# A change to a kernel

A Trainium2 kernel in raw Bass. Each change is traced through the code before it is run; then its result is given, and at the end why.

## The inputs

From the reference program:

~~~python
D_MODEL = 2048
BATCH = 1
SEQ = 256
DEPTH = 2
N_META = 16
CONF_W = 1024
CONF_K = 31
SC_W = 1024
SC_K = 3
AB_SIZES = (CONF_W, CONF_W, SC_W, SC_W, SC_W)
AB_IN = sum(AB_SIZES)
GLA_HEADS = 4
GLA_DK = 128
GLA_DV = 256
GLA_QK = GLA_HEADS * GLA_DK
GLA_V = GLA_HEADS * GLA_DV
GLA_RANK = 16
GLA_GATE_NORM = 16.0
GLA_CHUNK = 64
GLA_SIZES = (GLA_QK, GLA_QK, GLA_V, GLA_V, GLA_RANK)
RW_HEADS = 16
RW_N = 64
RW_W = RW_HEADS * RW_N
RW_DECAY_RANK = 64
RW_A_RANK = 64
RW_G_RANK = 128
RW_SIZES = (RW_W, RW_W, RW_W, RW_DECAY_RANK, RW_A_RANK, RW_G_RANK)
GLA_COLS = sum(GLA_SIZES)
RW_COLS = sum(RW_SIZES)
CD_IN = GLA_COLS + RW_COLS
RW_GN_EPS = 64e-5
D_FF = 5632
FFN_K = 3
EPS = 1e-6
LN_EPS = 1e-5
N_EVEN = (DEPTH + 1) // 2
N_ODD = DEPTH // 2
_first_inputs = first_inputs
_narrow_inputs = first_inputs
DEPTH_2 = 1
BRANCH_WIDTH = 1024
N_BRANCH = 3
A_HEADS = 8
A_KEY = 128
A_VAL = BRANCH_WIDTH // A_HEADS
A_FDIM = A_HEADS * A_KEY
A_CHUNK = 64
B_HEADS = 8
B_CONV = 4
def setup_inputs(seed=0):
    out = dict(first_inputs(seed))
    for name, value in second_inputs(seed + 1).items():
        if name != "x":
            out[name + "_2"] = value
    return out
def setup_inputs(seed=0):
    import zlib
    import numpy as np
    out = dict(_drawn_inputs(seed))
    spreads = {}
    factors = {'ssd_d_2': 64.0}
    for name, (base, spread) in spreads.items():
        noise = np.random.default_rng([zlib.crc32(name.encode()), seed]).standard_normal(out[name].shape)
        drawn = base * np.exp(spread * noise) if base else spread * noise
        out[name] = jnp.asarray(drawn.astype(out[name].dtype))
    for name, factor in factors.items():
        out[name] = (out[name] * factor).astype(out[name].dtype)
    return out
~~~

## The kernel

This version passes the check below. Parts that the changes do not touch are left out, as marked.

~~~python
import numpy as np
import concourse.bass as bass
from concourse import mybir
F32 = mybir.dt.float32
F32R = mybir.dt.float32r
I32 = mybir.dt.int32
ALU = mybir.AluOpType
ACT = mybir.ActivationFunctionType
P = 128
D = 2048
DK = D // P
META, SEQ = 16, 256
T = META + SEQ
TILES = [(0, META), (META, P), (META + P, P)]
CW = 1024 // P
CONF_K, SC_K, FFN_K, CONV_K = 31, 3, 3, 4
D_FF = 5632
FF = D_FF // P
FH = FF // 2
# ... lines 20 to 38 left out
VOFF, NROWS = {}, 0
# ... lines 40 to 43 left out
def order(*names):
    return {name: n + 1 for n, name in enumerate(names)}
class Phase:
    def __init__(self, n, jobs):
        self.n, self.jobs, self.base = n, jobs, 0
# ... lines 49 to 53 left out
def plan(a):
    def tiles(ap, first, per, kt=DK):
        view = ap.rearrange("(k p) n -> p k n", p=P)[:, 0:kt, :]
        return [(kt, P, lambda i, u=u: columns(view, first, i, per, u)) for u in range(per)]
    ab, cd, w2 = a["ab_w_in"][0], a["cd_w_in"][0], a["w_in_2"][0]
    ph = {}
    ph["ab_gate"] = Phase(2, tiles(ab, 1024, 4))
    ph["ab_val"] = Phase(2, tiles(ab, 0, 4))
    ph["ab_s"] = Phase(2, tiles(ab, 2048, 4) + tiles(ab, 3072, 4) + tiles(ab, 4096, 4))
    ph["ab_out"] = Phase(4, tiles(a["ab_w_out"][0], 0, 4))
    def ffn(layer):
        for f in range(2):
            up = a["ffn_w_up"][layer]
            val, gate = tiles(up, f * FH * P, 2), tiles(up, D_FF + f * FH * P, 2)
            ph[f"up{layer}{f}"] = Phase(FH // 2, [gate[0], val[0], gate[1], val[1]])
            down = a["ffn_w_down"][layer].rearrange("(k p) n -> p k n", p=P)
            half = FH // 2
            jobs = []
            for u in range(2):
                for part in range(2):
                    k0 = f * FH + part * half
# ... lines 75 to 78 left out
    ph["gla"] = Phase(6, tiles(cd, 0, 4))
    ph["glr"] = Phase(1, [(DK, META, lambda i: cdv[:, :, GLA_GLR:GLA_COLS])])
    ph["rw"] = Phase(6, tiles(cd, GLA_COLS, 4))
    ph["rw_low"] = Phase(1, tiles(cd, GLA_COLS + 24 * P, 2))
    ph["cd_out"] = Phase(4, tiles(a["cd_w_out"][0], 0, 4))
    ffn(1)
    w2v = w2.rearrange("(k p) n -> p k n", p=P)
    ph["in_a"] = Phase(8, tiles(w2, 0, 4))
# ... lines 87 to 91 left out
    jobs = []
# ... lines 93 to 98 left out
    base, behind = 0, [p.parts for p in ph.values()]
# ... lines 100 to 107 left out
def build(nc, a, out, stop=None):
    ph = plan(a)
# ... lines 110 to 122 left out
    x_hi, x_off = place("x_hi", [P, DK, T], F32R)
    x_lo, _ = place("x_lo", [P, DK, T], F32R)
    work2, _ = place("work2", [P, 2 * DK * T], F32, x_off)
    vec, _ = place("vec", [P, NROWS])
    ident, _ = place("ident", [P, P])
    ones, _ = place("ones", [P, P])
# ... lines 129 to 142 left out
    arena, arena_off = place("arena", [P, 18432])
    act_hi, _ = place("act_hi", [P, 24 * SEQ], F32R, arena_off)
    act_lo, _ = place("act_lo", [P, 24 * SEQ], F32R, arena_off + 4 * 24 * SEQ)
    ps = nc.alloc_psum_tensor("ps", [P, 8, 512], F32)
    def view(buf, first, *shape):
        n = 1
        for s in shape:
            n *= s
        v = buf[:, first:first + n]
        if len(shape) == 1:
            return v
        names = "abcd"[:len(shape)]
        return v.rearrange(f"p ({' '.join(names)}) -> p {' '.join(names)}", **dict(zip(names, shape)))
    def col(name, tile=0):
        first = VOFF[name]
        if isinstance(tile, int):
            return vec[:, first + tile:first + tile + 1]
        return vec[:, first:][:, bass.ds(tile, 1)]
    def cols(name, n, tile=0):
        return vec[:, VOFF[name] + tile:VOFF[name] + tile + n]
    sem = nc.alloc_semaphore
    loaded = [sem(f"loaded{r}") for r in range(RING)]
    rounded = sem("rounded")
    split = sem("split")
    multiplied = sem("multiplied")
    drained = [sem(f"drained{b}") for b in range(2)]
    met = sem("met")
# ... lines 170 to 177 stand in the diff
    seg_made = sem("seg_made")
    padded = sem("padded")
    out_turned, out_kept, out_stored = sem("out_turned"), [sem(f"out_kept{b}") for b in range(2)], sem("out_stored")
    gates_made, products_made, tile_summed = sem("gates_made"), sem("products_made"), [sem(f"tile_summed{b}") for b in range(2)]
    def trio(name):
        return sem(f"{name}_vector"), sem(f"{name}_scalar"), sem(f"{name}_tensor")
    def meet(eng, name):
        eng.drain().then_inc(met, 1)
        eng.wait_ge(met, 4 * MEETINGS[name])
# ... lines 187 to 195 stand in the diff
            for v, (u, k0, kt) in enumerate(p.parts):
                j, w, src = p.base + v, p.jobs[u][1], p.jobs[u][2]
                sp.wait_ge(split, i * n + (j + 1))
                settle(sp)
                sp.dma_start(raw[:, j % RING, 0:kt, 0:w], src(i)[:, k0:k0 + kt, :]).then_inc(loaded[j % RING], 16)
# ... lines 201 to 205 left out
    def round_part(act, p, i, v, kt):
# ... lines 207 to 209 left out
        nc.scalar.activation(w_hi[:, j % SLOTS, 0:kt], raw[:, j % RING, 0:kt], ACT.Copy).then_inc(rounded, 1)
    def split_part(dve, p, i, v, kt):
        j = p.base + v
        dve.wait_ge(rounded, i * len(p.parts) + (j + 1))
        nc.vector.tensor_tensor(w_lo[:, j % SLOTS, 0:kt], raw[:, j % RING, 0:kt],
                                w_hi[:, j % SLOTS, 0:kt].bitcast(F32), ALU.subtract).then_inc(split, 1)
    def run_phase(eng, p, work, prepare, last=False):
        def body(i, on):
            for v, (u, k0, _) in enumerate(p.parts):
                if on or v + AHEAD < len(p.parts):
                    prepare(eng, p, i, v + AHEAD, p.ahead[v])
                if k0 and work is not None:
                    work(i, u)
        n = p.n - 1 if last else p.n
        if n == 1:
            body(0, True)
        elif n > 1:
            with eng.Fori(0, n) as i:
                body(i, True)
        if last:
            body(p.n - 1, False)
    def result_ready(eng, p, i, u):
        eng.wait_ge(multiplied, i * len(p.parts) + (p.base + 2 * u + 2 + SLOTS))
    def multiply_job(pe, p, i, u, acc, moving, kt, w, start, stop):
        for v in (2 * u, 2 * u + 1):
            j, (_, k0, n) = p.base + v, p.parts[v]
            pe.wait_ge(split, i * len(p.parts) + (j + RING + 1))
            for k in range(n):
                mh, ml = moving(k0 + k)
                first, end = start and k0 + k == 0, stop and k0 + k == kt - 1
# ... lines 240 to 244 left out
    for name, p in ph.items():
        per = len(p.jobs) // 2 if name.startswith("down") else 0 if name == "out" else len(p.jobs)
# ... lines 247 to 250 left out
    def bank_free(pe, name, i, u):
        first, per = results[name]
        pe.wait_ge(drained[bank(name, u)], i * (per // 2) + ((first + u) // 2 + 1))
    def result_out(eng, name, i, u):
        first, per = results[name]
        eng.wait_ge(drained[bank(name, u)], i * (per // 2) + ((first + u) // 2 + 2))
    def phases_out(eng, name):
# ... lines 258 to 270 stand in the diff
            with pe.Fori(0, p.n) as i:
                body(i)
    def tile_of(buf, first, i, per):
        if isinstance(i, int):
            return buf[:, first + per * i]
        return buf[:, first:][:, bass.ds(i * per, 1)].rearrange("p a t -> p (a t)")
    def keep_results(act, name, to):
        p = ph[name]
        def work(i, u):
            result_ready(act, p, i, u)
            w, dst = p.jobs[u][1], to(i, u)
            nc.scalar.activation(dst, ps[0:w, bank(name, u), 0:dst.shape[-1]], ACT.Copy).then_inc(drained[bank(name, u)], 1)
        run_phase(act, p, work, round_part)
    def add_residual(dve, name):
        p = ph[name]
        def work(i, u):
            result_ready(dve, p, i, u)
# ... lines 288 to 317 stand in the diff
        for g in range(4):
            for k in range(4 * g, 4 * g + 4):
# ... lines 320 to 330 stand in the diff
    f_gate, f_val = view(arena, FT0, 2, T), view(arena, FT0 + 2 * T, 2, T)
    f_act, f_hid = view(arena, FT0 + 4 * T, 2, T), view(arena, FT0 + 6 * T, 2, T)
    def ffn_tap(layer, f, t, is_gate, i, s):
        return col("ffn_dw", i * 2 + ((layer * FFN_K + t) * 2 * FF + is_gate * FF + f * FH + s))
    def ffn_scalar(act, layer, f):
        name, n0 = f"up{layer}{f}", (2 * layer + f) * FH
        p = ph[name]
        def high(i, s):
            act.wait_ge(hid_made, i * 2 + (n0 + s + 1))
            nc.scalar.activation(tile_of(hid_hi, s, i, 2), f_hid[:, s], ACT.Copy).then_inc(hid_hi_made, 1)
        def work(i, u):
            s, is_gate = u // 2, 1 - u % 2
            if u == 2:
                high(i, 0)
            result_ready(act, p, i, u)
            nc.scalar.activation((f_gate if is_gate else f_val)[:, s], ps[:, bank(name, u), 0:T], ACT.Copy,
                                 scale=ffn_tap(layer, f, 2, is_gate, i, s)).then_inc(hid_tap, 1)
            if not is_gate:
                result_out(act, name, i, u - 1)
                nc.scalar.activation(f_act[:, s], f_gate[:, s], ACT.Silu).then_inc(hid_silu, 1)
# ... lines 351 to 357 stand in the diff
        def low(i, s):
            dve.wait_ge(hid_hi_made, i * 2 + (n0 + s + 1))
            nc.vector.tensor_tensor(tile_of(hid_lo, s, i, 2), f_hid[:, s], tile_of(hid_hi, s, i, 2).bitcast(F32),
                                    ALU.subtract).then_inc(hid_lo_made, 1)
        def work(i, u):
            s, is_gate = u // 2, 1 - u % 2
            if u == 2:
                low(i, 0)
            dst, acc = (f_gate if is_gate else f_val), ps[:, bank(name, u), 0:T]
            dve.wait_ge(hid_tap, i * 4 + (2 * n0 + u + 1))
            for back in (1, 2):
                mm = nc.vector.scalar_tensor_tensor(out=dst[:, s, back:T], in0=acc[:, 0:T - back],
                                                    scalar=ffn_tap(layer, f, 2 - back, is_gate, i, s),
                                                    in1=dst[:, s, back:T], op0=ALU.mult, op1=ALU.add)
                if back == 1:
                    dve.drain()
            mm.then_inc(drained[bank(name, u)], 1)
            if not is_gate:
                dve.drain()
                dve.wait_ge(hid_silu, i * 2 + (n0 + s + 1))
                nc.vector.tensor_tensor(f_hid[:, s], f_act[:, s], f_val[:, s], ALU.mult).then_inc(hid_made, 1)
            if u == 3:
                dve.drain()
                low(i, 1)
# ... lines 382 to 384 left out
        def add(i, u):
            if u % 2:
                result_ready(dve, p2, i, u)
                t = tile_of(h, u // 2, i, 2)
# ... lines 389 to 395 stand in the diff
        with pe.Fori(0, p.n) as i:
            for u, (kt, w, _) in enumerate(p.jobs):
# ... lines 398 to 400 left out
                multiply_job(pe, p, i, u, ps[:, bank(name, u // 2), 0:T],
                             lambda k: (hid_hi[:, part * half + k, :], hid_lo[:, part * half + k, :]),
                             kt, w, part == 0, part == 1)
    ab_sig, ab_sb, ab_sc = view(arena, 0, CW, T), view(arena, 2176, CW, T), view(arena, 4352, CW, T)
# ... lines 405 to 410 stand in the diff
    AB_T = order("sums", "squares")
    def ab_in_scalar(act):
        p = ph["ab_gate"]
        def gate(i, u):
            result_ready(act, p, i, u)
            nc.scalar.activation(tile_of(ab_sig, u, i, 4), ps[:, bank("ab_gate", u), 0:T],
                                 ACT.Sigmoid).then_inc(drained[bank("ab_gate", u)], 1)
# ... lines 418 to 420 left out
        def keep(i, u):
            if u < 8:
                result_ready(act, p2, i, u)
                nc.scalar.activation(tile_of(ab_sb if u < 4 else ab_sc, u % 4, i, 4), ps[:, bank("ab_s", u), 0:T],
                                     ACT.Copy).then_inc(drained[bank("ab_s", u)], 1)
        run_phase(act, p2, keep, round_part)
    def ab_in_vector(dve):
# ... lines 428 to 430 left out
        def gated(i, u):
            result_ready(dve, p, i, u)
            nc.vector.tensor_tensor(tile_of(ab_a, u, i, 4)[:, CONF_K - 1:], ps[:, bank("ab_val", u), 0:T],
                                    tile_of(ab_sig, u, i, 4), ALU.mult).then_inc(drained[bank("ab_val", u)], 1)
        run_phase(dve, p, gated, split_part)
        p2 = ph["ab_s"]
        def conv(i, u):
            if u >= 8:
                result_ready(dve, p2, i, u)
# ... lines 440 to 448 stand in the diff
                    nc.vector.tensor_scalar(dst, src[:, 0:T], wt, col("ab_conf_dw_b", i * 4 + tile), ALU.mult, ALU.add)
                else:
# ... lines 451 to 456 stand in the diff
                wt, dst = col("ab_sc_dw", t * CW + k), ab_sig[:, k]
                if t == 0:
                    nc.vector.tensor_scalar(dst, ab_s[:, k, 0:T], wt, None, ALU.mult)
# ... lines 460 to 469 left out
        nc.vector.tensor_tensor(ab_conv, ab_conv, mean, ALU.subtract).then_inc(ab_v, 1)
# ... lines 471 to 474 left out
        nc.vector.tensor_tensor(ab_conv, ab_conv, rstd, ALU.mult).then_inc(ab_v, 1)
        dve.wait_ge(ab_act, AB_S["a_hi"])
        nc.vector.tensor_tensor(x_lo[:, 0:CW], ab_conv, x_hi[:, 0:CW].bitcast(F32), ALU.subtract)
    def ab_scalar(act):
        act.wait_ge(ab_v, AB_V["s_made"])
        nc.scalar.activation(x_hi[:, CW:DK], ab_sb, ACT.Copy).then_inc(ab_act, 1)
        act.wait_ge(ab_t, AB_T["sums"])
        nc.scalar.activation(ps[:, 4, 0:T], ps[:, 2, 0:T], ACT.Copy, scale=1.0 / 1024).then_inc(ab_act, 1)
        act.wait_ge(ab_v, AB_V["centred"])
        nc.scalar.activation(ab_sc, ab_conv, ACT.Square).then_inc(ab_act, 1)
        act.wait_ge(ab_t, AB_T["squares"])
# ... lines 486 to 646 left out
    def gla_end_scalar(act):
        act.drain()
        sq = view(arena, 8976, CW, T)
        nc.scalar.activation(sq, o_gla, ACT.Square).then_inc(gle_s, 1)
# ... lines 651 to 654 left out
    def gla_end_tensor(pe):
        sq = view(arena, 8976, CW, T)
# ... lines 657 to 661 left out
    ZW = T + 1
    zr = view(arena, 0, 26, ZW)
    zt = zr[:, :, 1:ZW]
# ... lines 665 to 679 left out
    r_gin, r_gh = view(work2, 3072, NH, P), view(work2, 3584, NH, P)
# ... lines 681 to 688 stand in the diff
    RW_V = order("staged", "keys", "cum", "bonus", "ready",
                 *tile_stages([("p1", "m"), ("q2",), ("q4",), ("y4",), ("y8",), ("z1",), ("t32",), ("fe",)], ("z1", "t32")),
                 *[f"s{c}" for c in range(1, 9)], "end")
# ... lines 692 to 696 left out
    rwf_v, rwf_s, rwf_t = trio("rwf")
# ... lines 698 to 714 stand in the diff
        dve.wait_ge(seg_made, 2)
# ... lines 716 to 718 left out
        with dve.Fori(0, 8 // NP) as q:
# ... lines 720 to 744 left out
            dve.wait_ge(rw_s, S + RW_S["norm"])
# ... lines 746 to 844 left out
    def rw_scalar(act):
        with act.Fori(0, 8 // NP) as q:
# ... lines 847 to 872 left out
            for tt, (t0, n) in enumerate(TILES):
# ... lines 874 to 897 left out
                first, chunks = (0, 1) if tt == 0 else (4 * tt - 3, 4 if tt == 1 else 3)
# ... lines 899 to 1026 left out
    def rw_end_vector(dve):
        y, sq = zt[:, 8:16], view(arena, 7104, CW, T)
# ... lines 1029 to 1043 left out
    def rw_end_scalar(act):
        y, sq = zt[:, 8:16], view(arena, 7104, CW, T)
# ... lines 1046 to 1051 left out
    def rw_end_tensor(pe):
        y, sq = zt[:, 8:16], view(arena, 7104, CW, T)
# ... lines 1054 to 1069 left out
    S2 = SEQ
    TOKT = S2 // P
    def in_keep(act, name, to, c0=0):
# ... lines 1073 to 1261 left out
    lru_v, lru_s, lru_t = trio("lru")
    LRU_V = order("log_a", "ratio", "scanned")
    LRU_S = order("lambda", "gates", "a", "root", "silu")
# ... lines 1265 to 1271 stand in the diff
        dve.wait_ge(lru_s, LRU_S["lambda"])
        log1p_vector(dve, l_lam[:, 0], l_lam[:, 1], l_lam[:, 2], l_lam[:, 3])
# ... lines 1274 to 1280 left out
        nc.vector.tensor_tensor(l_r, l_r, l_lam[:, 3].unsqueeze(2).to_broadcast([P, CW, S2]), ALU.mult).then_inc(lru_v, 1)
# ... lines 1282 to 1303 left out
        for first, dst, bias in ((0, l_r, "rglru_ba_2"), (4, l_i, "rglru_bx_2")):
# ... lines 1305 to 1315 left out
        for first, w in ((0, wa), (4, wx)):
# ... lines 1317 to 1319 left out
    NX, GROUPS, SH = 12, 2, 16
# ... lines 1321 to 1342 left out
    sg_v, sg_t = sem("sg_vector"), sem("sg_tensor")
    SG_V, SG_T = order("staged", "out"), order("scores")
    sp_v, sp_s, sp_t = trio("sp")
    SP_V = order("staged", "shifted", "scores", "out")
    SP_S = order("decays", "state")
# ... lines 1348 to 1354 stand in the diff
                causal_conv(dve, c_pad, c_x, "ssd_conv_w_2", "ssd_conv_b_2", tile, NX // 2, i, NX)
        run_phase(dve, ph["in_cz"], conv, split_part)
        run_phase(dve, ph["dt"], None, split_part)
    def ssd_vector(dve):
# ... lines 1359 to 1377 left out
        with dve.Fori(0, GROUPS) as g:
            nc.vector.tensor_copy(c_bst, tile_of(c_x, 8, g, 1)).then_inc(sg_v, 1)
            dve.wait_ge(sg_t, g + SG_T["scores"])
            nc.vector.tensor_copy(c_btok, ps[:, 6, 0:S2].rearrange("p (a b) -> p a b", b=P))
            nc.vector.tensor_tensor(c_cb, ps[:, 7, 0:S2].rearrange("p (a b) -> p a b", b=P),
                                    le[:].unsqueeze(1).to_broadcast([P, TOKT, P]), ALU.mult).then_inc(sg_v, 1)
# ... lines 1384 to 1442 left out
    def ssd_tensor(pe):
        pe.wait_ge(ssd_s, SSD_S["to_end"])
        for n, src in enumerate((c_cum, c_dt, c_dec)):
            for j in range(TOKT):
                first = (n * TOKT + j) * SH
# ... lines 1448 to 1484 left out
    gate, prod = view(arena, 12288, 2, 3, S2), view(arena, 12288 + 6 * S2, 2, 3, S2)
    cat_hi_made = sem("cat_hi_made")
    def cat_scalar(act):
        for n in range(3):
            nc.scalar.activation(cat_hi[:, 8 * n:8 * n + 8], branches[:, 8 * n:8 * n + 8], ACT.Copy).then_inc(cat_hi_made, 1)
    def cat_vector(dve):
        for n in range(3):
            dve.wait_ge(cat_hi_made, n + 1)
            t = slice(8 * n, 8 * n + 8)
            nc.vector.tensor_tensor(cat_lo[:, t], branches[:, t], cat_hi[:, t].bitcast(F32), ALU.subtract)
    def out_scalar(act):
# ... lines 1496 to 1501 stand in the diff
                nc.scalar.activation(gate[:, u, n], ps[:, q % 6, 0:S2], ACT.Sigmoid).then_inc(gates_made, 1)
        run_phase(act, p, work, round_part, last=True)
    def out_vector(dve):
        p = ph["out"]
        def work(i, q):
            u, n, is_branch = q // 6, (q % 6) // 2, q % 2
            if is_branch:
                result_ready(dve, p, i, q)
# ... lines 1510 to 1519 stand in the diff
        with pe.Fori(0, p.n) as i:
            for q, (kt, w, _) in enumerate(p.jobs):
                u, n, is_branch = q // 6, (q % 6) // 2, q % 2
                pe.wait_ge(products_made if is_branch else gates_made, i * 6 + (3 * u + n + 1))
                operand = (cat_hi, cat_lo, 8 * n) if is_branch else (x_hi, x_lo, 0)
# ... lines 1525 to 1530 left out
    d_turned, start_v, a_exp = sem("d_turned"), sem("start_vector"), sem("a_exp")
# ... lines 1532 to 1536 left out
    def start_loads(act):
        def load(dst, src):
            act.dma_start(dst, src).then_inc(params_in, 16)
        for name, n in VECTORS:
            src, first, r = flat_rows(a[name]), VOFF[name], 0
# ... lines 1542 to 1587 left out
    def start_scalar(act):
        act.wait_ge(params_in, 16 * PARAM_DMAS)
        nc.scalar.activation(small[:, 3:4], small[:, 1:2], ACT.Exp).then_inc(a_exp, 1)
        for k in range(1, DK, 2):
            act.wait_ge(x_turned, k + 1)
            nc.scalar.activation(h[:, k], ps[:, k % 8, 0:T], ACT.Copy).then_inc(x_kept[1], 1)
        for v in range(AHEAD):
            round_part(act, ph["ab_gate"], 0, v, PART)
# ... lines 1596 to 1612 stand in the diff
            j, c = b // 4, slice((b % 4) * 512, (b % 4 + 1) * 512)
# ... lines 1614 to 1632 left out
    def start_pool(pool):
        pool.sem_inc(split, RING)
        pool.sem_inc(multiplied, SLOTS)
        for b in range(2):
            pool.sem_inc(drained[b], 1)
            pool.sem_inc(tile_summed[b], 1)
        pool.sem_inc(gates_made, 3)
        pool.sem_inc(products_made, 3)
# ... lines 1641 to 1674 left out
    def gla_pool(pool):
        pool.dma_start(g_w2, a["cd_gla_w2"][0]).then_inc(side_in, 16)
        pool.wait_ge(side_in, 16)
        pool.dma_start(side[0:64, 0:1024], a["cd_rw_w2"][0]).then_inc(side_in, 16)
        pool.dma_start(side[64:128, 0:1024], a["cd_rw_a2"][0]).then_inc(side_in, 16)
# ... lines 1680 to 1686 stand in the diff
        triangle(pool, level_mask[:, 0], P, 1, 0)
        triangle(pool, level_mask[:, 0], P, -1, 0)
        for level, m in enumerate(LEVELS, 1):
            triangle(pool, level_mask[:, level], 2 * m, 0, 0)
            v = level_mask[:, level].rearrange("p (a b) -> p a b", b=2 * m)
            pool.drain()
            nc.gpsimd.affine_select(out=v, in_=v, pattern=[[2 * m, P // (2 * m)], [0, 2 * m]], compare_op=ALU.is_ge, fill=0.0,
                                    base=m - 1, channel_multiplier=-1)
# ... lines 1695 to 1700 stand in the diff
            pool.dma_start(view(side, 1024 * n, CW, P), a[name][0].rearrange("h i j -> i h j")).then_inc(side_in, 16)
        nc.gpsimd.memset(l_x[:, :, 0:CONV_K - 1], 0.0).then_inc(padded, 1)
    def ssd_pool(pool):
        nc.gpsimd.memset(c_pad[:, :, 0:CONV_K - 1], 0.0).then_inc(padded, 1)
    block = nc.Block()
    with block:
# ... lines 1707 to 1712 left out
        def _(act):
            start_loads(act)
# ... lines 1715 to 1734 stand in the diff
            gla_prepare_scalar(act)
# ... lines 1736 to 1738 left out
            keep_results(act, "rw", lambda i, u: tile_of(zt, u, i, 4))
            keep_results(act, "rw_low", lambda i, u: tile_of(zt, 24 + u, i, 4))
# ... lines 1741 to 1743 left out
            rw_end_scalar(act)
# ... lines 1745 to 1761 stand in the diff
            meet(act, "hgrn")
# ... lines 1763 to 1772 left out
            meet(act, "ssd")
            cat_scalar(act)
# ... lines 1775 to 1789 stand in the diff
            meet(dve, "ab")
# ... lines 1791 to 1802 stand in the diff
            gla_prepare_vector(dve)
# ... lines 1804 to 1813 stand in the diff
            cd_cat_vector(dve)
            meet(dve, "cd_cat")
# ... lines 1816 to 1829 stand in the diff
            meet(dve, "hgrn")
            lru_in_vector(dve)
            meet(dve, "in_b")
# ... lines 1833 to 1837 left out
            meet(dve, "ssd")
            cat_vector(dve)
            meet(dve, "cat")
# ... lines 1841 to 1870 stand in the diff
            gla_end_tensor(pe)
            meet(pe, "gla")
            for name in ("rw", "rw_low"):
# ... lines 1874 to 1877 left out
            meet(pe, "rw")
# ... lines 1879 to 1894 stand in the diff
            for name in ("in_bx", "in_bz"):
                multiply_phase(pe, name, S2)
# ... lines 1897 to 1903 left out
            meet(pe, "ssd")
# ... lines 1905 to 1923 stand in the diff
    arrays = {name: np.ascontiguousarray(v) for name, v in inputs.items()}
# ... lines 1925 to 1929 left out
~~~

## The check

Each version is built for the chip and then run in the instruction-level simulator with its race detector on. The run must end, and the outputs must be finite and agree with the reference within bounds. A version can fail by a data race, a semaphore race, a deadlock, NaN or inf, wrong values, a read of memory that it has not written, or a refusal by the build. The simulator fills memory that was never written with NaN and refuses most reads of bytes that still belong to an earlier tile.

## Change 1, to the kernel above

~~~diff
--- before.py
+++ after.py
@@ -170,8 +170,9 @@
     params_in, masks_made = sem("params_in"), sem("masks_made")
     rows_turned, rows_kept = sem("rows_turned"), sem("rows_kept")
     x_turned, x_kept = sem("x_turned"), [sem(f"x_kept{b}") for b in range(2)]
-    norm_sq, norm_sum, norm_std = sem("norm_sq"), sem("norm_sum"), sem("norm_std")
-    norm_xn, norm_hi = sem("norm_xn"), sem("norm_hi")
+    norm_sq, norm_hi, norm_lo = ({n: sem(f"norm_{what}{n}") for n in which}
+                                 for what, which in (("sq", (0, 4, 5)), ("hi", (0, 1, 2, 3, 5)), ("lo", (0, 1, 2, 3, 5))))
+    norm_sum, norm_std, norm_xn = sem("norm_sum"), sem("norm_std"), sem("norm_xn")
     hid_tap, hid_silu, hid_made = sem("hid_tap"), sem("hid_silu"), sem("hid_made")
     hid_hi_made, hid_lo_made = sem("hid_hi_made"), sem("hid_lo_made")
     side_in = sem("side_in")
@@ -187,9 +188,8 @@
     passed = sem("passed")
     def settle(eng):
         eng.sem_inc(passed, 1)
-    MEETINGS = order("setup", "n0", "ab_in", "ab", "ab_out", "n1", "ffn0", "n2", "gla_in", "gla", "rw_in", "rw",
-                     "cd_cat", "cd_out", "n3", "ffn1", "n4", "n5", "in_a", "hgrn", "in_b", "rglru", "in_c", "ssd",
-                     "cat", "out", "n6", "end")
+    MEETINGS = order("setup", "ab_in", "ab", "ab_out", "ffn0", "gla_in", "gla", "rw_in", "rw", "cd_cat", "cd_out", "ffn1",
+                     "in_a", "hgrn", "in_b", "rglru", "in_c", "ssd", "cat", "out")
     def load_phase(sp, p):
         n = len(p.parts)
         def body(i):
@@ -258,13 +258,17 @@
         first = results[name][0]
         for b in range(2):
             eng.wait_ge(drained[b], (first - b + 1) // 2 + 1)
-    def multiply_phase(pe, name, n_cols):
+    def multiply_phase(pe, name, n_cols, norm=None):
         p = ph[name]
+        def operand(u, k):
+            if norm is not None and u == 0 and k % 4 == 0:
+                pe.wait_ge(norm_lo[norm], k // 4 + 1)
+            return x_hi[:, k, 0:n_cols], x_lo[:, k, 0:n_cols]
         def body(i):
             for u, (kt, w, _) in enumerate(p.jobs):
                 bank_free(pe, name, i, u)
                 multiply_job(pe, p, i, u, ps[0:w, bank(name, u), 0:n_cols],
-                             lambda k: (x_hi[:, k, 0:n_cols], x_lo[:, k, 0:n_cols]), kt, w, True, True)
+                             lambda k: operand(u, k), kt, w, True, True)
         if p.n == 1:
             body(0)
         else:
@@ -288,30 +292,58 @@
             t = tile_of(h, u, i, len(p.jobs))
             nc.vector.tensor_tensor(t, ps[:, bank(name, u), 0:T], t, ALU.add).then_inc(drained[bank(name, u)], 1)
         run_phase(dve, p, work, split_part)
+    def square_residual(act, name):
+        p = ph[name]
+        def work(i, u):
+            result_out(act, name, i, u)
+            square_tile(act, name, i, u, len(p.jobs), 0)
+        run_phase(act, p, work, round_part)
     xn = view(arena, 0, DK, T)
-    def norm_tensor(pe, n, c0):
+    sq_tile, sq_sum = view(arena, 15400, 2, T), arena[:, 15400 + 2 * T:15400 + 3 * T]
+    sq_made, sq_used, sq_summed = sem("sq_made"), [sem(f"sq_used{b}") for b in range(2)], sem("sq_summed")
+    BEHIND = {"ab_out": 0, "down01": 1, "cd_out": 2, "down11": 3, "out": 4}
+    def square_tile(act, name, i, u, per, c0):
+        act.wait_ge(sq_used[u % 2], i * (per // 2) + (BEHIND[name] * (DK // 2) + u // 2 + 1))
+        nc.scalar.activation(sq_tile[:, u % 2, c0:T], tile_of(h, u, i, per)[:, c0:T], ACT.Square).then_inc(sq_made, 1)
+    def sum_squares(pool, name, c0):
+        pool.wait_ge(norm_sum, (1, 2, 3, 4, 6)[BEHIND[name]])
+        nc.gpsimd.memset(sq_sum, 0.0)
+        with pool.Fori(0, DK // 2) as i:
+            for b in range(2):
+                pool.drain()
+                pool.wait_ge(sq_made, i * 2 + (BEHIND[name] * DK + b + 1))
+                nc.gpsimd.tensor_tensor(sq_sum[:, c0:T], sq_sum[:, c0:T], sq_tile[:, b, c0:T], ALU.add).then_inc(sq_used[b], 1)
+        pool.drain().then_inc(sq_summed, 1)
+    def norm_tensor(pe, n, c0, behind=None):
         w = T - c0
+        if behind is not None:
+            pe.wait_ge(sq_summed, BEHIND[behind] + 1)
+            nc.tensor.matmul(ps[:, 2, 0:w], ones[:], sq_sum[:, c0:T], start=True, stop=True).then_inc(norm_sum, 1)
+            return
         for g in range(4):
-            pe.wait_ge(norm_sq, 4 * n + g + 1)
+            pe.wait_ge(norm_sq[n], g + 1)
             for k in range(4 * g, 4 * g + 4):
                 mm = nc.tensor.matmul(ps[:, 2, 0:w], ones[:], xn[:, k, 0:w], start=(k == 0), stop=(k == DK - 1))
         mm.then_inc(norm_sum, 1)
-    def norm_scalar(act, n, c0, split_out):
+    def norm_scalar(act, n, c0, split_out, behind=None, after=None):
         w = T - c0
-        for g in range(4):
+        for g in range(4) if behind is None else ():
             t = slice(4 * g, 4 * g + 4)
-            nc.scalar.activation(xn[:, t, 0:w], h[:, t, c0:T], ACT.Square).then_inc(norm_sq, 1)
+            if after is not None:
+                act.wait_ge(norm_xn, 4 * after + g + 1)
+            nc.scalar.activation(xn[:, t, 0:w], h[:, t, c0:T], ACT.Square).then_inc(norm_sq[n], 1)
         act.wait_ge(norm_sum, n + 1)
         nc.scalar.activation(ps[:, 3, 0:w], ps[:, 2, 0:w], ACT.Sqrt, bias=eps[:, 0:1], scale=1.0 / D).then_inc(norm_std, 1)
-        for g in range(4):
+        for g in range(4) if split_out else ():
             t = slice(4 * g, 4 * g + 4)
-            if split_out:
-                act.wait_ge(norm_xn, 4 * n + g + 1)
-                nc.scalar.activation(x_hi[:, t, 0:w], xn[:, t, 0:w], ACT.Copy).then_inc(norm_hi, 1)
-            else:
-                act.sem_inc(norm_hi, 1)
+            act.wait_ge(norm_xn, 4 * n + g + 1)
+            nc.scalar.activation(x_hi[:, t, 0:w], xn[:, t, 0:w], ACT.Copy).then_inc(norm_hi[n], 1)
     def norm_vector(dve, n, c0, gain, to=None):
         w = T - c0
+        def low(g):
+            t = slice(4 * g, 4 * g + 4)
+            dve.wait_ge(norm_hi[n], g + 1)
+            nc.vector.tensor_tensor(x_lo[:, t, 0:w], xn[:, t, 0:w], x_hi[:, t, 0:w].bitcast(F32), ALU.subtract).then_inc(norm_lo[n], 1)
         dve.wait_ge(norm_std, n + 1)
         nc.vector.reciprocal(ps[:, 3, 0:w], ps[:, 3, 0:w])
         dve.drain()
@@ -320,11 +352,11 @@
                 mm = nc.vector.scalar_tensor_tensor(out=xn[:, k, 0:w] if to is None else to(k), in0=h[:, k, c0:T],
                                                     scalar=gain(k), in1=ps[:, 3, 0:w], op0=ALU.mult, op1=ALU.mult)
             mm.then_inc(norm_xn, 1)
+            if to is None and g:
+                low(g - 1)
         if to is None:
-            for g in range(4):
-                t = slice(4 * g, 4 * g + 4)
-                dve.wait_ge(norm_hi, 4 * n + g + 1)
-                nc.vector.tensor_tensor(x_lo[:, t, 0:w], xn[:, t, 0:w], x_hi[:, t, 0:w].bitcast(F32), ALU.subtract)
+            dve.drain()
+            low(3)
     hid_hi = act_hi[:, 0:FH * T].rearrange("p (k t) -> p k t", k=FH)
     hid_lo = act_lo[:, 0:FH * T].rearrange("p (k t) -> p k t", k=FH)
     FT0 = 2 * 24 * SEQ
@@ -351,7 +383,12 @@
             if u == 3:
                 high(i, 1)
         run_phase(act, p, work, round_part)
-        run_phase(act, ph[f"down{layer}{f}"], None, round_part)
+        name2 = f"down{layer}{f}"
+        def squares(i, u):
+            if u % 2:
+                result_out(act, name2, i, u // 2)
+                square_tile(act, name2, i, u // 2, 2, META * layer)
+        run_phase(act, ph[name2], squares if f else None, round_part)
     def ffn_vector(dve, layer, f):
         name, n0 = f"up{layer}{f}", (2 * layer + f) * FH
         p = ph[name]
@@ -389,7 +426,7 @@
                 nc.vector.tensor_tensor(t, ps[:, bank(name2, u // 2), 0:T], t, ALU.add).then_inc(drained[bank(name2, u // 2)], 1)
         run_phase(dve, p2, add, split_part)
     def ffn_tensor(pe, layer, f):
-        multiply_phase(pe, f"up{layer}{f}", T)
+        multiply_phase(pe, f"up{layer}{f}", T, None if f else 2 * layer + 1)
         name, half = f"down{layer}{f}", FH // 2
         p = ph[name]
         pe.wait_ge(hid_lo_made, (2 * layer + f + 1) * FH)
@@ -405,6 +442,7 @@
     ab_conv = view(arena, 6528, CW, T)
     ab_a = view(arena, 8704, CW, T + CONF_K - 1)
     ab_s = view(arena, 11136, CW, T + SC_K - 1)
+    ab_tap = arena[:, 13328:13328 + T]
     ab_v, ab_act, ab_t = trio("ab")
     AB_V = order("s_made", "centred", "normed")
     AB_S = order("s_hi", "mean", "squared", "std", "a_made", "a_hi")
@@ -440,9 +478,9 @@
                 result_out(dve, "ab_s", i, u - 4)
                 nc.vector.tensor_tensor(tile_of(ab_s, u - 8, i, 4)[:, SC_K - 1:], ps[:, bank("ab_s", u), 0:T],
                                         tile_of(ab_sc, u - 8, i, 4), ALU.mult).then_inc(drained[bank("ab_s", u)], 1)
-            tile, third = u // 3, u % 3
+            tile, quarter = u // 4, u % 4
             src, dst = tile_of(ab_a, tile, i, 4), tile_of(ab_conv, tile, i, 4)
-            for t in range((CONF_K * third + 2) // 3, (CONF_K * (third + 1) + 2) // 3):
+            for t in range((CONF_K * quarter + 3) // 4, (CONF_K * (quarter + 1) + 3) // 4):
                 dve.drain()
                 wt = col("ab_conf_dw", i * 4 + (t * CW + tile))
                 if t == 0:
@@ -451,6 +489,15 @@
                     nc.vector.scalar_tensor_tensor(out=dst, in0=src[:, t:t + T], scalar=wt, in1=dst,
                                                    op0=ALU.mult, op1=ALU.add)
         run_phase(dve, p2, conv, split_part)
+    def ab_in_pool(pool):
+        phases_out(pool, "ab_s")
+        for tile in (3, 7):
+            nc.gpsimd.tensor_copy(ab_conv[:, tile], col("ab_conf_dw_b", tile).to_broadcast([P, T]))
+            with pool.Fori(0, CONF_K) as t:
+                nc.gpsimd.tensor_tensor(ab_tap, ab_a[:, tile][:, bass.ds(t, T)], col("ab_conf_dw", t * CW + tile).to_broadcast([P, T]), ALU.mult)
+                pool.drain()
+                nc.gpsimd.tensor_tensor(ab_conv[:, tile], ab_conv[:, tile], ab_tap, ALU.add)
+                pool.drain()
     def ab_vector(dve):
         for t in range(SC_K):
             for k in range(CW):
@@ -681,8 +728,7 @@
     r_trans = view(work2, 4096, 8, NP, P)
     r_add = view(work2, 6144, 8, NP, RW_N)
     r_state = view(work2, 7168, 8, NP, RW_N)
-    rws_v, rws_s, rws_t = trio("rws")
-    RWS_V, RWS_S = order("mixed"), order("low")
+    rws_s, RWS_S = sem("rws_scalar"), order("low")
     rw_v, rw_s, rw_t = trio("rw")
     def tile_stages(stages, two):
         return [f"{st}{tt}{p_}" for tt in range(3) for group in stages if tt or group[0] not in two for p_ in range(NP) for st in group]
@@ -698,17 +744,19 @@
     RWF_V, RWF_S, RWF_T = order("centred"), order("squared", "std"), order("sums", "squares")
     def pair(buf, first, q):
         return buf[:, first:][:, bass.ds(q * NP, NP)]
-    def rw_mix_vector(dve):
-        for k in range(26):
-            d = arena[:, 7104 + (k % 2) * 544:7104 + (k % 2) * 544 + T]
-            nc.vector.tensor_tensor(d, zr[:, k, 0:T], zt[:, k], ALU.subtract)
-            dve.drain()
-            mm = nc.vector.scalar_tensor_tensor(out=zt[:, k], in0=d, scalar=col("cd_rw_mu", k), in1=zt[:, k],
-                                                op0=ALU.mult, op1=ALU.add)
-        mm.then_inc(rws_v, 1)
-        dve.drain()
+    def rw_in_vector(dve):
+        dve.wait_ge(padded, 1)
+        for name, first, per in (("rw", 0, 4), ("rw_low", 24, 2)):
+            def mix(i, u, name=name, first=first, per=per):
+                d = arena[:, 7104 + (u % 2) * T:7104 + (u % 2 + 1) * T]
+                z = tile_of(zr, first + u, i, per)
+                result_out(dve, name, i, u)
+                nc.vector.tensor_tensor(d, z[:, 0:T], z[:, 1:ZW], ALU.subtract)
+                dve.drain()
+                nc.vector.scalar_tensor_tensor(out=z[:, 1:ZW], in0=d, scalar=col("cd_rw_mu", i * per + (first + u)), in1=z[:, 1:ZW],
+                                               op0=ALU.mult, op1=ALU.add)
+            run_phase(dve, ph[name], mix, split_part)
     def rw_mix_scalar(act):
-        act.wait_ge(rws_v, RWS_V["mixed"])
         nc.scalar.activation(zt[0:64, 24], zt[0:64, 24], ACT.Tanh)
         nc.scalar.activation(zt[:, 25], zt[:, 25], ACT.Sigmoid).then_inc(rws_s, 1)
     def rw_vector(dve):
@@ -1265,7 +1313,7 @@
     LRU_T = order("gates")
     def lru_in_vector(dve):
         run_phase(dve, ph["in_bx"], None, split_part)
-        dve.wait_ge(padded, 1)
+        dve.wait_ge(padded, 2)
         phases_out(dve, "in_bz")
         run_phase(dve, ph["in_bz"], lambda i, u: causal_conv(dve, l_x, l_xc, "rglru_conv_w_2", "rglru_conv_b_2", u, 4, i, CW), split_part)
     def lru_vector(dve):
@@ -1348,7 +1396,7 @@
     SP_T = order("turned", "state", "mixed")
     def ssd_in_vector(dve):
         run_phase(dve, ph["in_xbc"], None, split_part)
-        dve.wait_ge(padded, 2)
+        dve.wait_ge(padded, 3)
         phases_out(dve, "in_cz")
         def conv(i, u):
             for tile in ((0, 1), (2,), (3, 4), (5,))[u]:
@@ -1496,6 +1544,9 @@
         p = ph["out"]
         def work(i, q):
             u, n, is_branch = q // 6, (q % 6) // 2, q % 2
+            if q % 6 == 5:
+                act.wait_ge(tile_summed[u], i + 2)
+                square_tile(act, "out", i, u, 2, META)
             if not is_branch:
                 result_ready(act, p, i, q)
                 act.wait_ge(tile_summed[u], i + 1)
@@ -1510,10 +1561,10 @@
                 dve.wait_ge(gates_made, i * 6 + (3 * u + n + 4))
                 nc.vector.tensor_tensor(prod[:, u, n], ps[:, q % 6, 0:S2], gate[:, u, n], ALU.mult).then_inc(products_made, 1)
                 dve.drain()
+                x = tile_of(h, u, i, 2)[:, META:]
+                mm = nc.vector.tensor_tensor(x, x, prod[:, u, n], ALU.add)
                 if n == 2:
-                    dve.sem_inc(tile_summed[u], 1)
-                x = tile_of(h, u, i, 2)[:, META:]
-                nc.vector.tensor_tensor(x, x, prod[:, u, n], ALU.add)
+                    mm.then_inc(tile_summed[u], 1)
         run_phase(dve, p, work, split_part, last=True)
     def out_tensor(pe):
         p = ph["out"]
@@ -1596,17 +1647,18 @@
     def end_tensor(pe):
         for b in range(8):
             j, k0 = b // 4, 4 * (b % 4)
+            pe.wait_ge(norm_xn, 4 * 6 + b % 4 + 1)
             for k in range(4):
-                mm = nc.tensor.transpose(ps[:, b, k * P:(k + 1) * P], xn[:, k0 + k, j * P:(j + 1) * P], ident[:])
+                mm = nc.tensor.transpose(ps[:, (b + 4) % 8, k * P:(k + 1) * P], xn[:, k0 + k, j * P:(j + 1) * P], ident[:])
             mm.then_inc(out_turned, 1)
     def end_keep(eng, parity):
         for b in range(parity, 8, 2):
             eng.wait_ge(out_turned, b + 1)
             dst = stage_out[:, b // 4, (b % 4) * 512:(b % 4 + 1) * 512]
             if parity:
-                nc.scalar.activation(dst, ps[:, b, :], ACT.Copy).then_inc(out_kept[1], 1)
+                nc.scalar.activation(dst, ps[:, (b + 4) % 8, :], ACT.Copy).then_inc(out_kept[1], 1)
             else:
-                nc.vector.tensor_copy(dst, ps[:, b, :]).then_inc(out_kept[0], 1)
+                nc.vector.tensor_copy(dst, ps[:, (b + 4) % 8, :]).then_inc(out_kept[0], 1)
     def end_store(sp):
         for b in range(8):
             sp.wait_ge(out_kept[b % 2], b // 2 + 1)
@@ -1680,7 +1732,7 @@
         pool.dma_start(side[:, 1024:2048], a["cd_rw_g2"][0]).then_inc(side_in, 16)
     def rw_pool(pool):
         scan_starts(pool, 2, [(0, 1, 1), (META, RW_CHUNK, SEQ // RW_CHUNK)])
-        nc.gpsimd.memset(zr[:, :, 0:1], 0.0)
+        nc.gpsimd.memset(zr[:, :, 0:1], 0.0).then_inc(padded, 1)
     def level_pool(pool):
         scan_starts(pool, 3, [(0, P, TOKT)])
         nc.gpsimd.memset(level_mask, 1.0)
@@ -1695,6 +1747,7 @@
             pool.drain()
             nc.gpsimd.memset(v[:, :, 0:m], 0.0)
     def hgrn_pool(pool):
+        pool.wait_ge(norm_sum, 5)
         nc.gpsimd.memset(arena[:, 12288:18432], 0.0)
     def lru_pool(pool):
         for n, name in enumerate(("rglru_wa_2", "rglru_wx_2")):
@@ -1715,20 +1768,17 @@
             start_scalar(act)
             meet(act, "setup")
             norm_scalar(act, 0, 0, True)
-            meet(act, "n0")
             ab_in_scalar(act)
             meet(act, "ab_in")
             ab_scalar(act)
             meet(act, "ab")
-            run_phase(act, ph["ab_out"], None, round_part)
+            square_residual(act, "ab_out")
             meet(act, "ab_out")
-            norm_scalar(act, 1, 0, True)
-            meet(act, "n1")
+            norm_scalar(act, 1, 0, True, "ab_out")
             for f in range(2):
                 ffn_scalar(act, 0, f)
             meet(act, "ffn0")
-            norm_scalar(act, 2, 0, True)
-            meet(act, "n2")
+            norm_scalar(act, 2, 0, True, "down01")
             keep_results(act, "gla", lambda i, u: tile_of(zg, u, i, 4))
             keep_results(act, "glr", lambda i, u: g_low)
             meet(act, "gla_in")
@@ -1745,17 +1795,14 @@
             meet(act, "rw")
             cd_cat_scalar(act)
             meet(act, "cd_cat")
-            run_phase(act, ph["cd_out"], None, round_part)
+            square_residual(act, "cd_out")
             meet(act, "cd_out")
-            norm_scalar(act, 3, 0, True)
-            meet(act, "n3")
+            norm_scalar(act, 3, 0, True, "cd_out")
             for f in range(2):
                 ffn_scalar(act, 1, f)
             meet(act, "ffn1")
-            norm_scalar(act, 4, META, False)
-            meet(act, "n4")
-            norm_scalar(act, 5, META, True)
-            meet(act, "n5")
+            norm_scalar(act, 4, META, False, "down11")
+            norm_scalar(act, 5, META, True, after=4)
             in_keep(act, "in_a", hz)
             meet(act, "in_a")
             hgrn_scalar(act)
@@ -1775,15 +1822,13 @@
             meet(act, "cat")
             out_scalar(act)
             meet(act, "out")
-            norm_scalar(act, 6, META, False)
-            meet(act, "n6")
+            norm_scalar(act, 6, META, False, "out")
             end_keep(act, 1)
         @block.vector
         def _(dve):
             start_vector(dve)
             meet(dve, "setup")
             norm_vector(dve, 0, 0, lambda k: col("norm_mix", k))
-            meet(dve, "n0")
             ab_in_vector(dve)
             meet(dve, "ab_in")
             ab_vector(dve)
@@ -1791,12 +1836,10 @@
             add_residual(dve, "ab_out")
             meet(dve, "ab_out")
             norm_vector(dve, 1, 0, lambda k: col("norm_ffn", k))
-            meet(dve, "n1")
             for f in range(2):
                 ffn_vector(dve, 0, f)
             meet(dve, "ffn0")
             norm_vector(dve, 2, 0, lambda k: col("norm_mix", DK + k))
-            meet(dve, "n2")
             for name in ("gla", "glr"):
                 run_phase(dve, ph[name], None, split_part)
             meet(dve, "gla_in")
@@ -1804,10 +1847,8 @@
             gla_heads_vector(dve)
             gla_end_vector(dve)
             meet(dve, "gla")
-            for name in ("rw", "rw_low"):
-                run_phase(dve, ph[name], None, split_part)
+            rw_in_vector(dve)
             meet(dve, "rw_in")
-            rw_mix_vector(dve)
             rw_vector(dve)
             rw_end_vector(dve)
             meet(dve, "rw")
@@ -1816,14 +1857,11 @@
             add_residual(dve, "cd_out")
             meet(dve, "cd_out")
             norm_vector(dve, 3, 0, lambda k: col("norm_ffn", DK + k))
-            meet(dve, "n3")
             for f in range(2):
                 ffn_vector(dve, 1, f)
             meet(dve, "ffn1")
             norm_vector(dve, 4, META, lambda k: col("norm_final", k), lambda k: h[:, k, META:T])
-            meet(dve, "n4")
             norm_vector(dve, 5, META, lambda k: col("norm_w_2", k))
-            meet(dve, "n5")
             run_phase(dve, ph["in_a"], None, split_part)
             meet(dve, "in_a")
             hgrn_vector(dve)
@@ -1841,30 +1879,26 @@
             out_vector(dve)
             meet(dve, "out")
             norm_vector(dve, 6, META, lambda k: col("final_norm_w_2", k), lambda k: xn[:, k, 0:S2])
-            meet(dve, "n6")
             end_keep(dve, 0)
         @block.tensor
         def _(pe):
             start_tensor(pe)
             meet(pe, "setup")
             norm_tensor(pe, 0, 0)
-            meet(pe, "n0")
             for name in ("ab_gate", "ab_val", "ab_s"):
-                multiply_phase(pe, name, T)
+                multiply_phase(pe, name, T, 0 if name == "ab_gate" else None)
             meet(pe, "ab_in")
             ab_tensor(pe)
             meet(pe, "ab")
             multiply_phase(pe, "ab_out", T)
             meet(pe, "ab_out")
-            norm_tensor(pe, 1, 0)
-            meet(pe, "n1")
+            norm_tensor(pe, 1, 0, "ab_out")
             for f in range(2):
                 ffn_tensor(pe, 0, f)
             meet(pe, "ffn0")
-            norm_tensor(pe, 2, 0)
-            meet(pe, "n2")
+            norm_tensor(pe, 2, 0, "down01")
             for name in ("gla", "glr"):
-                multiply_phase(pe, name, T)
+                multiply_phase(pe, name, T, 2 if name == "gla" else None)
             meet(pe, "gla_in")
             gla_prepare_tensor(pe)
             gla_heads_tensor(pe)
@@ -1879,16 +1913,13 @@
             meet(pe, "cd_cat")
             multiply_phase(pe, "cd_out", T)
             meet(pe, "cd_out")
-            norm_tensor(pe, 3, 0)
-            meet(pe, "n3")
+            norm_tensor(pe, 3, 0, "cd_out")
             for f in range(2):
                 ffn_tensor(pe, 1, f)
             meet(pe, "ffn1")
-            norm_tensor(pe, 4, META)
-            meet(pe, "n4")
+            norm_tensor(pe, 4, META, "down11")
             norm_tensor(pe, 5, META)
-            meet(pe, "n5")
-            multiply_phase(pe, "in_a", S2)
+            multiply_phase(pe, "in_a", S2, 5)
             meet(pe, "in_a")
             hgrn_tensor(pe)
             meet(pe, "hgrn")
@@ -1905,19 +1936,24 @@
             meet(pe, "cat")
             out_tensor(pe)
             meet(pe, "out")
-            norm_tensor(pe, 6, META)
-            meet(pe, "n6")
+            norm_tensor(pe, 6, META, "out")
             end_tensor(pe)
         @block.gpsimd
         def _(pool):
-            behind = {"n2": gla_pool, "gla": rw_pool, "rw": level_pool, "n5": hgrn_pool, "hgrn": lru_pool, "rglru": ssd_pool}
+            behind = {
+                "setup": lambda: ab_in_pool(pool), "ab": lambda: sum_squares(pool, "ab_out", 0),
+                "ab_out": lambda: sum_squares(pool, "down01", 0), "ffn0": lambda: gla_pool(pool), "gla": lambda: rw_pool(pool),
+                "rw": lambda: level_pool(pool), "cd_cat": lambda: sum_squares(pool, "cd_out", 0),
+                "cd_out": lambda: sum_squares(pool, "down11", META), "ffn1": lambda: hgrn_pool(pool), "hgrn": lambda: lru_pool(pool),
+                "rglru": lambda: ssd_pool(pool), "cat": lambda: sum_squares(pool, "out", META),
+            }
             start_pool(pool)
+            for b in range(2):
+                pool.sem_inc(sq_used[b], 1)
             for name in MEETINGS:
-                if name == "end":
-                    break
                 meet(pool, name)
                 if name in behind:
-                    behind[name](pool)
+                    behind[name]()
 def kernel(**inputs):
     import concourse.bacc as bacc
     from concourse.bass_utils import run_bass_kernel_spmd
~~~

### Trace

**1. Hunks, in order.**
- `norm_sq`, `norm_hi`, `norm_lo` become dicts by norm; `norm_lo` is new.
- `MEETINGS` loses n0 to n6 and end.
- `multiply_phase` gains `norm`.
- New `square_residual`, `square_tile`, `sum_squares`; buffers `sq_tile`, `sq_sum` at arena 15400 to 16216. Norms 1, 2, 3, 4, 6 use the running sum.
- `norm_vector` interleaves the low part.
- The ffn down phase squares on scalar.
- Pool convolves tiles 3 and 7 through `ab_tap`, arena 13328 to 13600; the vector engine splits in quarters.
- The rw mix moves into its phases; `padded` thresholds rise by one.
- `out` squares; `tile_summed` moves to the last add.
- End transposes shift banks by 4 and wait on `norm_xn`.
- Pool work moves to other meetings.

**2. Meetings.** Every call site of n0 to n6 goes with its name, on scalar, vector, tensor and pool. "end" was only a break. Four engines add to `met`, each with a `drain`, so thresholds 4·index still fit. Unprinted sync-engine lines cannot be checked.

**3. Can a result overwrite `xn` while the low part reads it, with n0 gone?** `ab_sig` starts at arena 0, as `xn` does. The first sigmoid needs `multiplied` for job 0, whose loop reaches k=12 with `norm_lo[0]` ≥ 4. So all four low parts are complete, and each followed `norm_hi`. The same chain covers up00, gla, up10 and in_a, whose norms 1, 2, 3, 5 are all keys of `norm_lo`. Later trips of `Fori` wait on met thresholds. No overwrite.

**4. `low` on the vector engine.** At g=1, `low(0)` waits `norm_hi` ≥ 1. Scalar raised it after `norm_xn` ≥ 4n+1, which fires when the group's last product completes. The same-engine read-after-write that the Trainium skill's vector page warns about is thus covered by a semaphore. `low(3)` has a `drain` as well. Scalar never waits on `norm_lo`, and vector raises `norm_xn` for a group before the `low` that waits for scalar's `norm_hi` of that group, so there is no cycle.

**5. Norms 4 and 5 without a meeting.** `norm_xn` reaches 20 in norm 4; scalar's squares in norm 5 wait 17 to 20 before reading `h`. The tensor engine rewrites bank 2 only after `norm_sq[5]`, which follows the norm 4 Sqrt. Scalar rewrites bank 3 only after `norm_sum` ≥ 6, hence after value 20, when vector has left bank 3. Banks are ordered.

**6. `square_tile` counts.** `sq_used[b]` starts at 1 and gains 8 per phase. For ab_out, i=0,u=0 waits 1; i=0,u=2 waits 2; i=3,u=3 waits 6+0+1+1=8, which is seven earlier uses plus one. For out, i=7 waits 7+32+1=40: 39 uses plus one. Pool waits `sq_made` ≥ 2i+16·BEHIND+b+1, matching scalar's tile order.

Is `h` complete when squared? `result_out` waits for the drained increment attached to the residual add: (first+u)//2+2 counts the initial one and this result. In down, u odd gives result u//2 with per 2. `META * layer` agrees with norms 2 and 4. Yes, complete.

**7. `sq_sum` lifetime.** The memset waits `norm_sum` at 1, 2, 3, 4, 6, each past the previous reader of the buffer. `drain` stands before each accumulate. The matmul waits `sq_summed`. `hgrn_pool`, now after ffn1, would overwrite 12288 to 18432 while norm 4 reads `sq_sum`; its new `pool.wait_ge(norm_sum, 5)` stops exactly that.

Space: ffn temporaries end at 12288+8·272=14464; `prod` ends at 12288+3072=15360. Both lie below 15400. `gla_pool` now overlaps norm 2; the placement of `g_w2` is left out.

**8. Pool convolution.** `phases_out(pool, "ab_s")`: first=16, both banks wait 9, which are all gate and value results plus the initial one. Increments within a bank are serialized by `bank_free`. `ab_a` data is therefore written; the writer of its 30 padding columns is in left-out lines.

Trip t=30 reads columns 30 to 301 of 302. Weight index t·8+tile equals vector's `i * 4 + (t * CW + tile)`. The bias copy, tap product and add are separated by drains. Operands are SBUF only, as Pool requires. `ab_s` ends at 11136+8·274=13328, exactly where `ab_tap` begins.

Vector's quarters run 0–8, 8–16, 16–24, 24–31 on tiles 0, 1, 2 of each i. All 31 taps are covered, and tiles 3 and 7 are Pool's alone. Pool meets "ab_in" only afterwards, before `ab_vector`.

**9. rw mix.** Scalar's keep raises `drained`; vector's `result_out` waits for that result, then reads `z[:, 0:T]`. Column 0 is ordered by `padded` ≥ 1. Pool's order is rw, lru, ssd, so 2 and 3 are right for the later waits.

`d` spans 7104 to 7648, above `zr`'s end at 7098. A drain separates subtract and update; reuse of `d` two jobs later has another drain between. mu index i·4+u, and 24+u in rw_low, equals the tile index. `rw_mix_scalar` lost its wait on `rws_v`, but it follows "rw_in", at which vector drained.

Can vector block scalar? Both prepare v+AHEAD before their work at v, so rounding precedes the wait. No cycle.

**10. `out`.** At q=5 scalar waits `tile_summed[0]` ≥ i+2: initial one, i earlier tiles, this one. The increment now sits on the third add, so `h` is final. Successive adds have the next product's `drain` between them. Scalar has already made gate n=2 and rounded what vector needs at this step, so vector can arrive. The gate wait i+1 still holds, merely later.

**11. End.** Norm 6 raises `norm_xn` to 25 through 28. Transpose b=0 waits 25 and writes bank 4. b=6 writes bank 2 and b=7 bank 3, after 27 and 28. Bank 2's reader Sqrt finished before `norm_std`; bank 3's last vector read is value 28. Both copies read `(b + 4) % 8`.

One consequence remains: scalar may write `stage_out` for b=1 after value 26, while vector still reads `h` tiles 8 to 15 and writes `xn`. Where `stage_out` lies is left out; no overlap can be shown.

**12. Small items.** `norm_sq[4]` is unused, harmlessly. Some dozen semaphores are added; the total cannot be formed. `rws_v` has no printed user left.

**13. Weighing.** No printed line gives a fault. The riskiest new access is `hgrn_pool`'s early memset over `sq_sum`, closed by `pool.wait_ge(norm_sum, 5)`; next is the early write of bank 3 in the end transposes, closed by the `norm_xn` wait. Residual doubt is the unseen placement of `stage_out` and `g_w2`. The forecast is a pass.

Verdict before the run: it passes the check (chance of passing: 82 in 100).

### Result

The version passed the check.

## Why change 1 passed

A near version failed with a data race:

~~~text
RaceCondition: Single-core race (core 0)
READ(arena_73) without proper synchronization with prior op WRITE(arena_73) which is Pool instruction #320, but this READ is only synchronized with Pool instructions through #319.
Prior Instruction I-17938 :  PL Memset wait:S[met]>=48 out=[dt.float32@arena_73_set+12288:[[18432, 128], [1, 6144]]] mode=Const constant=0 
Current Instruction I-15357 :  PE Matmult wait:S[sq_summed]>=4 out=[dt.float32@ps_set+1024:[[4096, 128], [1, 256]]] in=[dt.float32@arena_73_set+15960:[[18432, 128], [1, 256]], dt.float32@ones_58_set:[[128, 128], [1, 128]]] start_tensor_calc=True stop_tensor_calc=True tile_size=(128, 128) tile_position=(0, 0)  update:S[norm_sum]++1
~~~

From that version to this one:

~~~diff
--- before.py
+++ after.py
@@ -1748,4 +1748,5 @@
             nc.gpsimd.memset(v[:, :, 0:m], 0.0)
     def hgrn_pool(pool):
+        pool.wait_ge(norm_sum, 5)
         nc.gpsimd.memset(arena[:, 12288:18432], 0.0)
     def lru_pool(pool):
~~~

The easiest place to break was `hgrn_pool`. The removed meeting `n5` used to hold its memset back; it now follows `ffn1`, the twelfth meeting, hence `S[met]>=48` in the near version's message. That meeting does not wait for norm 4, whose matmul reads `sq_sum` afterwards.

The numbers tie. `sq_sum` starts at 15400 + 2·272 = 15944; norm 4 skips META = 16, giving the printed 15960 with 256 columns. The memset covers 12288 to 18432. I-15357 waits `S[sq_summed]>=4`, which is `BEHIND["down11"] + 1`, so that wait orders it only behind the sum; the message puts it behind Pool instructions through #319, and no further. The memset I-17938 is Pool #320, and nothing kept it from running first. Zeros would then enter norm 4's sum (not run).

The version here adds `pool.wait_ge(norm_sum, 5)`. Norms 0 to 4 each raise `norm_sum` once, from the matmul, so value 5 means that the read is complete. The Trainium skill's PSUM page states that engine-attached updates fire on completion. The rule, from the message and the code: buffer reuse on another engine needs a wait that covers the reader's completion, not only the reader's wait on the writer.

On a chip. No chip run of this version is shown, and a pass in the simulator leaves that open.

The trace in hindsight. Step 7 decided it: it found `hgrn_pool`'s new position, the overlap with `sq_sum` and the wait that closes it; step 13 ranked this access first, as the near run confirms.

One false sentence, in step 8: "The bias copy, tap product and add are separated by drains." No drain stands between the copy and the first product; the first drain follows the product. It still precedes the first add, so the conclusion holds.

Steps 7, 8 and 11 left `g_w2`, the writer of `ab_a`'s padding and `stage_out` to unprinted lines. The pass settles these for the simulator only.

To carry over. When a meeting is removed and a memset moves earlier, list every buffer inside its range, including newly placed ones, and check that the memset waits on the completion of each last reader.
